# A change to a kernel

A Trainium2 kernel in Tile for eight cores. Each change is traced through the code before it is run; then its result is given, and at the end why.

## The inputs

From the reference program:

~~~python
D_MODEL = 2048
BATCH = 1
SEQ = 256
DEPTH = 1
CHUNK = 64
Q_BLOCK = 128
FOX_HEADS = 8
FOX_HEAD_DIM = 128
DIFF_HEADS = 8
DIFF_QK_DIM = 64
DIFF_HEAD_DIM = 2 * DIFF_QK_DIM
ROPE_DIM = DIFF_QK_DIM // 4
ROPE_THETA = 500000.0
D_FF = 5504
CONV_WIDTH = 3
EPS = 1e-6
NEG_INF = -1e30
FOX_W = FOX_HEADS * FOX_HEAD_DIM
DIFF_W = DIFF_HEADS * DIFF_HEAD_DIM
MIX_W = FOX_W + DIFF_W
IN_COLS = 3 * FOX_W + FOX_HEADS + 3 * DIFF_W
kernel_name = "hybrid_fox_diffattn_convffn"
_drawn_inputs = setup_float32
def setup_float32(seed: int = 0) -> dict:
    key = jax.random.key(0)
    ks = jax.random.split(key, 20)
    f32 = jnp.float32
    nrm = lambda k, shape, s: jax.random.normal(k, shape, f32) * s
    gain = lambda k, shape: 1.0 + 0.02 * jax.random.normal(k, shape, f32)
    return {
        "x": jax.random.normal(ks[0], (BATCH, SEQ, D_MODEL), f32),
        "norm1_g": gain(ks[1], (DEPTH, D_MODEL)),
        "w_in": nrm(ks[2], (DEPTH, D_MODEL, IN_COLS), D_MODEL ** -0.5),
        "b_forget": 3.0 + 0.5 * jax.random.normal(ks[3], (DEPTH, FOX_HEADS), f32),
        "fox_q_g": gain(ks[4], (DEPTH, FOX_HEAD_DIM)),
        "fox_k_g": gain(ks[5], (DEPTH, FOX_HEAD_DIM)),
        "diff_q_g": gain(ks[6], (DEPTH, DIFF_QK_DIM)),
        "diff_k_g": gain(ks[7], (DEPTH, DIFF_QK_DIM)),
        "lam_q1": nrm(ks[8], (DEPTH, DIFF_QK_DIM), 0.1),
        "lam_k1": nrm(ks[9], (DEPTH, DIFF_QK_DIM), 0.1),
        "lam_q2": nrm(ks[10], (DEPTH, DIFF_QK_DIM), 0.1),
        "lam_k2": nrm(ks[11], (DEPTH, DIFF_QK_DIM), 0.1),
        "diff_subln_g": gain(ks[12], (DEPTH, DIFF_HEAD_DIM)),
        "w_out": nrm(ks[13], (DEPTH, MIX_W, D_MODEL), MIX_W ** -0.5),
        "norm2_g": gain(ks[14], (DEPTH, D_MODEL)),
        "w_up": nrm(ks[15], (DEPTH, D_MODEL, 2 * D_FF), D_MODEL ** -0.5),
        "conv_w": nrm(ks[16], (DEPTH, CONV_WIDTH, 2 * D_FF), CONV_WIDTH ** -0.5),
        "conv_b": nrm(ks[17], (DEPTH, 2 * D_FF), 0.02),
        "w_down": nrm(ks[18], (DEPTH, D_FF, D_MODEL), D_FF ** -0.5),
    }
def setup_float32(seed=0):
    import zlib
    import numpy as np
    out = dict(_drawn_inputs(seed))
    spreads = {}
    factors = {'norm1_g': 2.754,
     'fox_q_g': 8.0,
     'fox_k_g': 8.0,
     'diff_q_g': 4.749,
     'diff_k_g': 5.14,
     'lam_k1': 8.0,
     'lam_q2': 8.0,
     'diff_subln_g': 5.8,
     'norm2_g': 4.179,
     'conv_b': 4.385}
    for name, (base, spread) in spreads.items():
        noise = np.random.default_rng([zlib.crc32(name.encode()), seed]).standard_normal(out[name].shape)
        drawn = base * np.exp(spread * noise) if base else spread * noise
        out[name] = __import__('jax').numpy.asarray(drawn.astype(out[name].dtype))
    for name, factor in factors.items():
        out[name] = (out[name] * factor).astype(out[name].dtype)
    return out
def setup_inputs():
    return {k: jnp.asarray(v).astype(jnp.bfloat16) for k, v in setup_float32(0).items()}
~~~

## The kernel

This version passes the check below.

~~~python
import numpy as np
import ml_dtypes
import concourse.bass as bass
from concourse import mybir
F32 = mybir.dt.float32
BF = mybir.dt.bfloat16
HF = mybir.dt.float16
ALU = mybir.AluOpType
ACTF = mybir.ActivationFunctionType
AX = mybir.AxisListType
ET = mybir.EngineType
GROUP = [list(range(8))]
EPS = 1e-6
S8 = ("core_a", "core_b", "hbm")
def input_shard_spec():
    return {
        "w_out": (None, None, S8),
        "w_down": (None, None, S8),
        "norm2_g": (None, S8),
    }
NF = 48
def _tables():
    cf = np.zeros((2, 128, NF), np.float32)
    cb = np.zeros((2, 128, 256), np.float32)
    p = np.arange(128)
    inv = 500000.0 ** (-np.arange(0, 16, 2, dtype=np.float32) / np.float32(16))
    for t in range(2):
        fox = 1.0 if t == 0 else 0.0
        nm = np.zeros(128) if t == 0 else ((p % 64) < 16).astype(np.float32)
        cf[t, :, 0] = fox
        cf[t, :, 1] = 1 - fox
        cf[t, :, 2] = fox * 128 ** -0.5
        cf[t, :, 3] = (1 - fox) * 64 ** -0.5
        cf[t, :, 4] = 1.0 if t == 0 else (p < 64)
        cf[t, :, 5] = 0.0 if t == 0 else (p >= 64)
        cf[t, :, 6] = (1 / 128 if t == 0 else 1 / 64) ** 0.5
        cf[t, :, 7] = EPS
        cf[t, :, 8] = nm
        cf[t, :, 9] = 1 - nm
        cf[t, :, 10] = -0.5 * (1 - fox)
        cf[t, :, 11] = 1.0
        for b in range(2):
            ang = (p + 128 * b).astype(np.float32)[:, None] * inv[None, :]
            cf[t, :, 16 + 16 * b : 24 + 16 * b] = np.cos(ang) if t else 1.0
            cf[t, :, 24 + 16 * b : 32 + 16 * b] = np.sin(ang) if t else 0.0
        cf[t, :, 12] = -fox
        ok = (p[None, :] <= p[:, None]) if t == 0 else ((p[None, :] // 64) <= (p[:, None] // 64))
        m = np.where(ok, 0.0, -1e30)
        cb[t, :, 0:128] = m
        cb[t, :, 128:256] = -fox * (p[:, None] <= p[None, :])
    return cf, cb.astype(ml_dtypes.bfloat16), np.eye(128, dtype=ml_dtypes.bfloat16), np.eye(128, dtype=np.float16)
def _pb(ap, n):
    return ap[0:1, :].broadcast_to([128, n])
def kernel(tc, ins, outs):
    nc = tc.nc
    V, A, P, T, SP = nc.vector, nc.scalar, nc.gpsimd, nc.tensor, nc.sync
    x, w_in, w_out = ins["x"], ins["w_in"], ins["w_out"]
    w_up, w_down, out = ins["w_up"], ins["w_down"], outs[0]
    cf_np, cb_np, id_np, idh_np = _tables()
    cf_d = nc.inline_tensor(cf_np, name="cfconst")
    cb_d = nc.inline_tensor(cb_np, name="cbconst")
    id_d = nc.inline_tensor(id_np, name="idconst")
    idh_d = nc.inline_tensor(idh_np, name="idhconst")
    def rsq(dst, src, eps, scale=-0.5):
        A.activation(dst, src, ACTF.Ln, bias=eps)
        return A.activation(dst, dst, ACTF.Exp, scale=scale)
    def sync_after(inst, prev):
        tc.add_manual_dep(inst, prev.name, mybir.DependencyInfo(mybir.DependencyClass.Sync, mybir.DependencyReason.DATA), reason="pace")
    with tc.sbuf_pool(name="sb", bufs=1) as sb, tc.tile_pool(name="ps", bufs=2, space=bass.MemoryType.PSUM) as ps:
        def st(shape, dt, name):
            return sb.tile(shape, dt, name=name)
        def pst(shape, dt, tag):
            return ps.tile(shape, dt, tag=tag, name="ps" + tag, bufs={"v": 1, "x": 1}.get(tag, 2))
        pid = SP.partition_id()
        ty = pid // 4
        jj = pid % 4
        ident = st([128, 128], BF, "ident")
        identh = st([128, 128], HF, "identh")
        g1r = st([16, 128], BF, "g1r")
        g2r = st([2, 128], BF, "g2r")
        A.dma_start(out=ident[:], in_=id_d[:, :])
        A.dma_start(out=g1r[:], in_=ins["norm1_g"][0, :].rearrange("(k p) -> k p", p=128))
        xs = sb.tile([128, 2, 2048], BF, name="xs", tag="xs")
        wq = sb.tile([128, 16, 512], BF, name="wq", tag="wq")
        wv = st([128, 16, 256], BF, "wv")
        wz = st([128, 16, 2], BF, "wz")
        cf = st([128, NF], F32, "cf")
        cb = st([128, 256], BF, "cb")
        qoff = ty * 3080 + jj * 256
        def wsl(k0, kn, off, n):
            return w_in[0, k0 * 128 : (k0 + kn) * 128, bass.ds(off, n)].rearrange("(k p) c -> p k c", p=128)
        def ldw(k0, kn, j):
            dst = wq[:, k0 : k0 + kn, 256 * j : 256 * j + 256] if j < 2 else wv[:, k0 : k0 + kn, :]
            SP.dma_start(out=dst, in_=wsl(k0, kn, qoff + 1024 * j, 256))
        SP.dma_start(out=xs[:, 0, 0:1024], in_=x[0, 0:128, 0:1024])
        SP.dma_start(out=xs[:, 0, 1024:2048], in_=x[0, 0:128, 1024:2048])
        for c in range(4):
            ldw(4 * c, 4, 0)
            ldw(4 * c, 4, 1)
            if c == 1:
                SP.dma_start(out=cf[:], in_=cf_d[bass.ds(ty, 1), :, :].rearrange("a p f -> (a p) f"))
        SP.dma_start(out=wz[:], in_=wsl(0, 16, jj * 2 + 3072, 2))
        bfr = st([128, 2], BF, "bfr")
        SP.dma_start(out=bfr[:], in_=_pb(ins["b_forget"][:, bass.ds(jj * 2, 2)], 2))
        for c in range(2):
            SP.dma_start(out=xs[:, 1, 1024 * c : 1024 * c + 1024], in_=x[0, 128:256, 1024 * c : 1024 * c + 1024])
        SP.dma_start(out=identh[:], in_=idh_d[:, :])
        ldw(0, 8, 2)
        SP.dma_start(out=cb[:], in_=cb_d[bass.ds(ty, 1), :, :].rearrange("a p f -> (a p) f"))
        ldw(8, 8, 2)
        prow = st([1, 640], BF, "prow")
        def ldrow(lst):
            for nm, o, n in lst:
                P.dma_start(out=prow[:, o : o + n], in_=ins[nm][0:1, :])
        ldrow([("fox_q_g", 0, 128), ("fox_k_g", 128, 128), ("diff_q_g", 256, 64), ("diff_k_g", 320, 64)])
        ldrow([("lam_q1", 384, 64), ("lam_k1", 448, 64), ("lam_q2", 512, 64), ("lam_k2", 576, 64)])
        subr = st([128, 1], BF, "subr")
        P.dma_start(out=subr[:], in_=ins["diff_subln_g"][0, :].rearrange("(p o) -> p o", o=1))
        P.dma_start(out=g2r[:], in_=ins["norm2_g"][0, :].rearrange("(k p) -> k p", p=128))
        xo = st([128, 2, 256], BF, "xo")
        SP.dma_start(out=xo[:], in_=x[0, :, bass.ds(pid * 256, 256)].rearrange("(b p) c -> p b c", p=128))
        wo = st([128, 16, 256], BF, "wo")
        pace = []
        def paced(out_, in_, depth=3):
            i = SP.dma_start(out=out_, in_=in_)
            if len(pace) >= depth:
                sync_after(_ins(i), _ins(pace[-depth]))
            pace.append(i)
        for c in range(4):
            paced(wo[:, 4 * c : 4 * c + 4], w_out[0, 512 * c : 512 * c + 512, :].rearrange("(k p) c -> p k c", p=128))
        wu = st([128, 16, 1376], BF, "wu")
        goff = pid * 688
        cvr = st([11, 4, 128], BF, "cvr")
        V.memset(cvr[:], 0.0)
        def ldu(c0, c1):
            for g in range(2):
                for c in range(4):
                    paced(wu[:, 4 * c : 4 * c + 4, 688 * g + c0 : 688 * g + c1],
                          w_up[0, 512 * c : 512 * c + 512, bass.ds(goff + 5504 * g + c0, c1 - c0)].rearrange("(k p) c -> p k c", p=128))
        ldu(0, 256)
        for g in range(2):
            o = goff + 5504 * g
            SP.dma_start(out=cvr[5 * g : 5 * g + 5, 0:3, :], in_=ins["conv_w"][0, :, bass.ds(o, 640)].rearrange("j (i p) -> i j p", p=128))
            SP.dma_start(out=cvr[5 * g : 5 * g + 5, 3, :], in_=ins["conv_b"][0, bass.ds(o, 640)].rearrange("(i p) -> i p", p=128))
            SP.dma_start(out=cvr[10:11, 0:3, 64 * g : 64 * g + 48], in_=ins["conv_w"][0:1, :, bass.ds(o + 640, 48)])
            SP.dma_start(out=cvr[10:11, 3, 64 * g : 64 * g + 48], in_=ins["conv_b"][0:1, bass.ds(o + 640, 48)])
        ldu(256, 512)
        ldu(512, 688)
        wd = st([128, 8, 6, 256], BF, "wd")
        for r in range(8):
            paced(wd[:, r, 0:5], w_down[0, r * 688 : r * 688 + 640, :].rearrange("(k p) c -> p k c", p=128))
        paced(wd[0:48, :, 5, :], w_down[0].rearrange("(r q) c -> q r c", q=688)[640:688])
        A.preload_act_table_set("natural_log_exp_and_others")
        fl, dl, ffs, dds, m0, m1, ssc, epc, nmc, omc, mhd, one, nfx = (cf[:, i : i + 1] for i in range(13))
        onesb = st([128, 128], BF, "onesb")
        V.memset(onesb[:], 1.0)
        onef = st([1, 1], F32, "onef")
        V.memset(onef[:], 1.0)
        def warm(n):
            w = pst([128, 512], F32, "v")
            for _ in range(n):
                T.matmul(w[:, 0:256], wrm[:, 0:128], wrm[:], start=True, stop=True)
        gt = st([128, 18], F32, "gt")
        wrm = st([128, 256], BF, "wrm")
        V.memset(wrm[:], 0.0)
        junk = st([128, 2048], BF, "junk")
        ssp = st([128, 2, 4], F32, "ssp")
        ssx = st([128, 2], F32, "ssx")
        r1 = st([128, 2], F32, "r1")
        epr = st([128, 2], F32, "epr")
        epe = st([128, 1], F32, "epe")
        V.memset(epe[:], EPS)
        cco = st([128, 2], F32, "cco")
        V.memset(cco[:], 1.0)
        xT = st([128, 16, 256], HF, "xT")
        G = st([128, 2, 128], F32, "G")
        gcol = st([128, 4], F32, "gcol")
        CC = st([128, 2, 2, 16], HF, "CC")
        SS = st([128, 2, 2, 16], HF, "SS")
        Gr = st([128, 2, 16], F32, "Gr")
        gsub = st([128, 1], F32, "gsub")
        U = st([128, 128], F32, "U")
        kT = st([128, 2, 256], HF, "kT")
        vS = st([128, 2, 256], HF, "vS")
        lf = st([128, 2, 2], F32, "lf")
        Ms = [[st([128, 8, 128], HF, f"M{b}{h}") for h in range(2)] for b in range(2)]
        Xs = [[st([128, 8, 128], HF, f"X{b}{h}") for h in range(2)] for b in range(2)]
        x1 = [st([128, 2, 128], HF, f"x1{b}") for b in range(2)]
        R2 = [st([128, 128], F32, f"R2{b}") for b in range(2)]
        vb = st([128, 6, 2, 258], BF, "vb")
        cvf = st([128, 4, 11], F32, "cvf")
        wl = st([128, 16, 112], BF, "wl")
        act = [[st([128, 2, 128], BF, f"act{b}{g}") for g in range(3)] for b in range(2)]
        ATw = sb.tile([128, 4, 8, 2, 128], BF, name="ATw", tag="wq")
        ATx = [st([128, 8, 2, 128], BF, f"ATx{g}") for g in range(2)]
        AT = [[ATw[:, g] for g in range(3)], [ATw[:, 3], ATx[0][:], ATx[1][:]]]
        fs = [st([128, 256], BF, f"fs{b}") for b in range(2)]
        fax = sb.tile([128, 2, 2048], BF, name="fax", tag="xs")
        P.memset(vb[:, :, :, 0:2], 0.0)
        P.memset(wl[:, :, 48:64], 0.0)
        for b in range(2):
            P.memset(act[b][2][:], 0.0)
        xpt = {}
        def xpose(b, c):
            xpt[b, c] = pst([128, 4, 128], BF, "s" if b and c < 2 else "t")
            for k in range(4):
                T.transpose(xpt[b, c][:, k], xs[:, b, (4 * c + k) * 128 : (4 * c + k + 1) * 128], ident[:])
        def xcopy(b, p, eng):
            src = xpt[b, p // 2][:, 2 * (p % 2) : 2 * (p % 2) + 2]
            ts = slice(b * 128, b * 128 + 128)
            if eng == "V":
                V.tensor_tensor(xT[:, 2 * p : 2 * p + 2, ts], src, gt[:, 2 * p : 2 * p + 2].unsqueeze(2).broadcast_to([128, 2, 128]), ALU.mult)
            else:
                for k in range(2):
                    A.activation(xT[:, 2 * p + k, ts], src[:, k], ACTF.Copy, scale=gt[:, 2 * p + k : 2 * p + k + 1])
        def ssq(b, c, n):
            w = 2048 // n
            A.activation(junk[:, c * w : (c + 1) * w], xs[:, b, c * w : (c + 1) * w], ACTF.Square, scale=2048 ** -0.5, accum_out=ssp[:, b, c : c + 1])
        def ssqfin(b, n):
            V.tensor_reduce(ssx[:, b : b + 1], ssp[:, b, 0:n], AX.X, ALU.add)
            rsq(r1[:, b : b + 1], ssx[:, b : b + 1], epe[:])
            V.tensor_scalar(epr[:, b : b + 1], ssx[:, b : b + 1], EPS, EPS, ALU.add, ALU.mult)
        qks = [pst([128, 512], F32, "a") for _ in range(2)]
        def qkp(b, k0, k1):
            for k in range(k0, k1):
                T.matmul(qks[b][:], xT[:, k, b * 128 : (b + 1) * 128], wq[:, k], start=(k == 0), stop=(k == 15))
        def gains():
            pg = pst([128, 384], F32, "s")
            T.matmul(pg[:], onesb[0:1, :], prow[:, 0:384], start=True, stop=True)
            for j in range(2):
                s_f, s_d = (ffs, dds) if j == 0 else (fl, dl)
                V.tensor_scalar(G[:, j].rearrange("p (a b) -> p a b", a=2), pg[:, 256 + 64 * j : 320 + 64 * j].unsqueeze(1).broadcast_to([128, 2, 64]), s_d, None, ALU.mult)
                V.scalar_tensor_tensor(G[:, j], pg[:, 128 * j : 128 * j + 128], s_f, G[:, j], ALU.mult, ALU.add)
            V.tensor_scalar(Gr[:], G[:, :, 0:16], dl, fl, ALU.mult, ALU.add)
            for b in range(2):
                cs = cf[:, 16 + 16 * b : 24 + 16 * b].unsqueeze(1).broadcast_to([128, 2, 8])
                sn = cf[:, 24 + 16 * b : 32 + 16 * b].unsqueeze(1).broadcast_to([128, 2, 8])
                for hh in range(2):
                    P.tensor_tensor(CC[:, b, :, 8 * hh : 8 * hh + 8], Gr[:, :, 8 * hh : 8 * hh + 8], cs, ALU.mult)
                    P.tensor_tensor(SS[:, b, :, 8 * hh : 8 * hh + 8], Gr[:, :, 8 * hh : 8 * hh + 8], sn, ALU.mult)
            P.tensor_copy(out=U[:], in_=cb[:, 128:256])
            P.tensor_scalar(gsub[:], subr[:], 0.8, dl, ALU.mult, ALU.mult)
            P.tensor_scalar(gsub[:], gsub[:], fl, None, ALU.add)
        def gains_col():
            pt = pst([128, 2], F32, "s")
            for j in range(2):
                T.matmul(pt[:, j : j + 1], G[0:1, j], onef[:], start=(j == 0), stop=True, skip_group_check=True)
            V.tensor_scalar(gcol[:, 0:2], pt[:], omc, nmc, ALU.mult, ALU.add)
            V.tensor_scalar(gcol[:, 2:3], gcol[:, 0:1], m0, None, ALU.mult)
            V.tensor_scalar(gcol[:, 3:4], gcol[:, 0:1], m1, None, ALU.mult)
        ls = st([128, 4], F32, "ls")
        lp = st([128, 2, 64], F32, "lp")
        nl = st([128, 1], F32, "nl")
        def lam_a():
            pl = pst([128, 4, 64], F32, "x")
            T.matmul(pl[:], onesb[0:1, :], prow[:, 384:640].rearrange("p (a b) -> p a b", a=4), start=True, stop=True)
            V.tensor_copy(out=lp[:], in_=pl[:, 0:4:2])
            V.tensor_tensor(lp[:], lp[:], pl[:, 1:4:2], ALU.mult)
            V.tensor_reduce(ls[:, 0:2], lp[:], AX.X, ALU.add)
        def lam_b():
            A.activation(ls[:, 2:4], ls[:, 0:2], ACTF.Exp)
        def lam_c():
            V.scalar_tensor_tensor(nl[:], ls[:, 3:4], -0.2, ls[:, 2:3], ALU.add, ALU.subtract)
            V.tensor_scalar(cco[:, 1:2], nl[:], dl, None, ALU.mult)
        class Blk:
            pass
        B_ = [Blk(), Blk()]
        for b in range(2):
            z = B_[b]
            z.sq = st([128, 512], F32, f"sq{b}")
            z.ss = st([128, 8], F32, f"ss{b}")
            z.se = st([128, 8], F32, f"se{b}")
            z.y = st([128, 512], HF, f"y{b}")
            z.t1 = st([128, 2, 4, 16], HF, f"t1{b}")
            z.t2 = st([128, 2, 4, 16], HF, f"t2{b}")
            z.z = st([128, 2], F32, f"z{b}")
            z.za = st([128, 2], F32, f"za{b}")
            z.qm = st([128, 2, 2, 128], HF, f"qm{b}")
            z.pr = st([128, 2, 2, 128 * (b + 1)], HF, f"pr{b}")
            z.mx = st([128, 4], F32, f"mx{b}")
            z.sm = st([128, 4], F32, f"sm{b}")
            z.dg = st([128, 4, 128], HF, f"dg{b}")
            z.aT = st([128, 2, b + 1, 128], HF, f"aT{b}")
            z.so = st([128, 2, 128], BF, f"so{b}")
            z.rs = st([128, 2, 128], F32, f"rs{b}")
            z.mo = st([128, 2, 128], HF, f"mo{b}")
            z.xg = st([128, 2, 128], HF, f"xg{b}")
            z.sx = st([128, 2, 128], BF, f"sx{b}")
            z.srow = st([1, 128], BF, f"srow{b}")
            z.sall = st([1, 8, 128], BF, f"sall{b}")
            z.s = [None, None]
            z.o = [None, None]
            z.xp = [None, None]
        def sqs(b):
            z = B_[b]
            for j in range(2):
                js = slice(256 * j, 256 * j + 256)
                A.activation(z.sq[:, js], qks[b][:, js], ACTF.Square, scale=ssc)
                V.tensor_reduce(z.ss[:, 4 * j : 4 * j + 4], z.sq[:, js].rearrange("p (g d) -> p g d", d=64), AX.X, ALU.add)
            sv, sev = (t[:].rearrange("p (g c) -> p g c", c=2) for t in (z.ss, z.se))
            for c in range(2):
                V.scalar_tensor_tensor(sev[:, :, c], sv[:, :, 1 - c], fl, sv[:, :, c], ALU.mult, ALU.add)
        def ses(b):
            rsq(B_[b].se[:], B_[b].se[:], epr[:, b : b + 1])
        def ynorm(b):
            z = B_[b]
            for j in range(2):
                js = slice(256 * j, 256 * j + 256)
                V.tensor_tensor(z.y[:, js].rearrange("p (g d) -> p g d", d=64), qks[b][:, js].rearrange("p (g d) -> p g d", d=64),
                                z.se[:, 4 * j : 4 * j + 4].unsqueeze(2).broadcast_to([128, 4, 64]), ALU.mult)
            yv = z.y[:].rearrange("p (j g d) -> p j g d", j=2, d=64)
            bc = lambda t: t[:, b].unsqueeze(2).broadcast_to([128, 2, 4, 16])
            V.tensor_tensor(z.t1[:], yv[:, :, :, 0:16], bc(CC), ALU.mult)
            V.tensor_tensor(z.t2[:], yv[:, :, :, 0:16], bc(SS), ALU.mult)
            V.tensor_tensor(yv[:, :, :, 0:8], z.t1[:, :, :, 0:8], z.t2[:, :, :, 8:16], ALU.subtract)
            V.tensor_tensor(yv[:, :, :, 8:16], z.t1[:, :, :, 8:16], z.t2[:, :, :, 0:8], ALU.add)
        pvs = [None, None]
        def vp(b, k0, k1):
            if k0 == 0:
                pvs[b] = pst([128, 256], F32, "v")
            for k in range(k0, k1):
                T.matmul(pvs[b][:], xT[:, k, b * 128 : (b + 1) * 128], wv[:, k], start=(k == 0), stop=(k == 15))
        def vcopy(b):
            A.activation(vS[:, b], pvs[b][:], ACTF.Copy, scale=r1[:, b : b + 1])
        def zp(b):
            z = B_[b]
            z.pz = pst([128, 2], F32, "x")
            for k in range(16):
                T.matmul(z.pz[:], xT[:, k, b * 128 : (b + 1) * 128], wz[:, k], start=(k == 0), stop=(k == 15))
        def zv(b):
            z = B_[b]
            V.scalar_tensor_tensor(z.z[:], z.pz[:], r1[:, b : b + 1], bfr[:], ALU.mult, ALU.add)
            V.scalar_tensor_tensor(z.za[:], z.z[:], -1.0, z.z[:], ALU.mult, ALU.min)
        def za(b):
            z = B_[b]
            A.activation(z.za[:], z.za[:], ACTF.Exp)
            A.activation(z.za[:], z.za[:], ACTF.Ln, bias=one)
        def zf(b):
            z = B_[b]
            V.scalar_tensor_tensor(lf[:, b], z.z[:], 0.0, z.za[:], ALU.min, ALU.subtract)
        def ytr(b):
            z = B_[b]
            z.ptk = pst([128, 2, 128], HF, "t")
            z.ptq = pst([128, 2, 128], HF, "t")
            for i in (2, 3, 0, 1):
                T.transpose((z.ptk if i > 1 else z.ptq)[:, i % 2], z.y[:, i * 128 : (i + 1) * 128], identh[:])
        def qkm(b):
            z = B_[b]
            A.activation(kT[:, :, b * 128 : (b + 1) * 128], z.ptk[:], ACTF.Copy, scale=gcol[:, 1:2])
            V.tensor_scalar(z.qm[:, 0], z.ptq[:], gcol[:, 2:3], None, ALU.mult)
            V.tensor_scalar(z.qm[:, 1], z.ptq[:], gcol[:, 3:4], None, ALU.mult)
        def scores(b, h):
            z = B_[b]
            kn = 128 * (b + 1)
            s = z.s[h] = pst([128, 2, kn], F32, "s")
            T.matmul(s[:, 0, 0:128], lf[:, 0, h : h + 1].broadcast_to([128, 128]), U[:], start=True, stop=False, skip_group_check=True)
            if b:
                T.matmul(s[:, 0, 128:256], lf[:, 0, h : h + 1].broadcast_to([128, 128]), nfx.broadcast_to([128, 128]), start=False, stop=False, skip_group_check=True)
                T.matmul(s[:, 0, 128:256], lf[:, 1, h : h + 1].broadcast_to([128, 128]), U[:], start=False, stop=False, skip_group_check=True)
            for c in range(2):
                T.matmul(s[:, c], z.qm[:, c, h], kT[:, h, 0:kn], start=False, stop=False, skip_group_check=True)
            T.matmul(s[:, :, kn - 128 : kn], ident[:], cb[:, 0:128].unsqueeze(1).broadcast_to([128, 2, 128]), start=False, stop=True, skip_group_check=True)
        def smax(b, h):
            z = B_[b]
            V.tensor_reduce(z.mx[:, 2 * h : 2 * h + 2], z.s[h][:], AX.X, ALU.max, negate=True)
        def sexp(b, h):
            z = B_[b]
            for c in range(2):
                i = 2 * h + c
                A.activation(z.pr[:, h, c], z.s[h][:, c], ACTF.Exp, bias=z.mx[:, i : i + 1], accum_out=z.sm[:, i : i + 1])
        def sdiag(b, h):
            z = B_[b]
            hs = slice(2 * h, 2 * h + 2)
            V.reciprocal(z.sm[:, hs], z.sm[:, hs])
            V.tensor_tensor(z.sm[:, hs], z.sm[:, hs], cco[:], ALU.mult)
            for c in range(2):
                i = 2 * h + c
                V.tensor_scalar(z.dg[:, i], identh[:], z.sm[:, i : i + 1], None, ALU.mult)
        def pam(b, h):
            z = B_[b]
            z.pa = pst([128, b + 1, 128], F32, "x")
            for kb in range(b + 1):
                for c in range(2):
                    T.matmul(z.pa[:, kb], z.pr[:, h, c, kb * 128 : (kb + 1) * 128], z.dg[:, 2 * h + c], start=(c == 0), stop=(c == 1), skip_group_check=True)
            A.activation(z.aT[:, h], z.pa[:], ACTF.Copy)
        def av(b, h):
            z = B_[b]
            z.o[h] = pst([128, 128], F32, "s")
            for kb in range(b + 1):
                T.matmul(z.o[h][:], vS[:, kb, h * 128 : (h + 1) * 128], z.aT[:, h, kb], start=(kb == 0), stop=(kb == b))
            A.activation(z.so[:, h], z.o[h][:], ACTF.Square, scale=128 ** -0.5)
        def pn(b, h):
            z = B_[b]
            pn_ = pst([128, 128], F32, "t")
            T.matmul(pn_[:], onesb[:], z.so[:, h], start=True, stop=True)
            A.activation(z.rs[:, h], pn_[:], ACTF.Ln, bias=epc)
            A.activation(z.rs[:, h], z.rs[:, h], ACTF.Exp, scale=mhd)
            V.scalar_tensor_tensor(z.mo[:, h], z.o[h][:], gsub[:], z.rs[:, h], ALU.mult, ALU.mult)
            gather(Ms[b][h], z.mo[:, h], f"m{b}{h}")
        def op_half(b, kk, h):
            z = B_[b]
            cs = slice(kk * 128, (kk + 1) * 128)
            if h == 0:
                z.xp[kk] = pst([128, 128], F32, "xs"[kk])
                T.matmul(z.xp[kk][:], xo[:, b, cs], ident[:], start=True, stop=False)
            for r in range(8):
                T.matmul(z.xp[kk][:], wo[:, 2 * r + h, cs], Ms[b][h][:, r], start=False, stop=(h == 1 and r == 7))
        def op_send(b, kk):
            z = B_[b]
            V.tensor_scalar(z.xg[:, kk], z.xp[kk][:], gt[:, 16 + kk : 17 + kk], None, ALU.mult)
            gather(Xs[b][kk], z.xg[:, kk], f"x{b}{kk}")
            A.activation(z.sx[:, kk], z.xp[kk][:], ACTF.Square, scale=2048 ** -0.5)
        def op_sum(b):
            z = B_[b]
            sp_ = pst([1, 128], F32, "t")
            for kk in range(2):
                T.matmul(sp_[:], onesb[:, 0:1], z.sx[:, kk], start=(kk == 0), stop=(kk == 1))
            A.activation(z.srow[:], sp_[:], ACTF.Copy)
            gather(z.sall, z.srow[:], f"s{b}")
            for kk in range(2):
                V.tensor_copy(out=x1[b][:, kk], in_=z.xp[kk][:])
        def op_r2(b):
            rp = pst([128, 128], F32, "t")
            for r in range(8):
                T.matmul(rp[:], onesb[0:1, :], B_[b].sall[:, r], start=(r == 0), stop=(r == 7))
            rsq(R2[b][:], rp[:], epc)
        us = {}
        uc = [0]
        def up_mm(b, i, g, j0=0, j1=16):
            key = (b, i)
            if key not in us:
                uc[0] += 1
                us[key] = pst([128, 2, 128], F32, "aav"[uc[0] % 3])
            u = us[key]
            M = 128 if i < 5 else 112
            for j in range(j0, j1):
                k = 2 * (j % 8) + j // 8
                w = wl[:, k] if i == 5 else wu[:, k, 688 * g + i * 128 : 688 * g + i * 128 + 128]
                T.matmul(u[0:M, g], w, Xs[b][j // 8][:, j % 8], start=(j == 0), stop=(j == 15), skip_group_check=True)
        c3s = {}
        def conv(b, i):
            u = us[b, i]
            t0 = 2 + b * 128
            if i < 5:
                V.tensor_tensor(vb[:, i, :, t0 : t0 + 128], u[:], R2[b][:].unsqueeze(1).broadcast_to([128, 2, 128]), ALU.mult)
                parts = [(vb[:, i, g], i + 5 * g, 128) for g in range(2)]
            else:
                V.tensor_tensor(vb[0:112, 5, 0, t0 : t0 + 128], u[0:112, 0], R2[b][0:112], ALU.mult)
                parts = [(vb[0:112, 5, 0], 10, 112)]
            c1s = []
            for src, ci, M in parts:
                c1 = sb.tile([128, 128], F32, name="c1", bufs=4)
                A.activation(c1[0:M], src[:, t0 : t0 + 128], ACTF.Identity, scale=cvf[0:M, 2, ci : ci + 1], bias=cvf[0:M, 3, ci : ci + 1])
                c1s.append(c1)
            res = []
            for (src, ci, M), c1 in zip(parts, c1s):
                c2 = sb.tile([128, 128], F32, name="c2", bufs=3)
                V.scalar_tensor_tensor(c2[0:M], src[:, t0 - 1 : t0 + 127], cvf[0:M, 1, ci : ci + 1], c1[0:M], ALU.mult, ALU.add)
                c3 = sb.tile([128, 128], BF, name="c3", bufs=16)
                V.scalar_tensor_tensor(c3[0:M], src[:, t0 - 2 : t0 + 126], cvf[0:M, 0, ci : ci + 1], c2[0:M], ALU.mult, ALU.add)
                res.append(c3)
            c3s[b, i] = res
        def glu(b, i):
            dst = act[b][i // 2][:, i % 2]
            sg = sb.tile([128, 128], BF, name="sg", bufs=3)
            if i < 5:
                cg, cv_ = c3s[b, i]
                A.activation(sg[:], cg[:], ACTF.Silu)
                V.tensor_tensor(dst, sg[:], cv_[:], ALU.mult)
            else:
                (cg,) = c3s[b, i]
                vl = sb.tile([128, 128], BF, name="vl")
                A.activation(sg[0:48], cg[0:48], ACTF.Silu)
                A.activation(vl[0:48], cg[64:112], ACTF.Copy)
                V.tensor_tensor(dst[0:48], sg[0:48], vl[0:48], ALU.mult)
        def send_act(b, g):
            gather(AT[b][g], act[b][g][:], f"a{b}{g}", "R p n f -> S p R n f")
        def down(b, gorder):
            ov = out[0, b * 128 : (b + 1) * 128, :].rearrange("p (r f) -> p r f", r=8)
            halves = [(0, 256)] if b == 0 else [(0, 128), (128, 256)]
            for hi, (c0, c1) in enumerate(halves):
                d = pst([128, c1 - c0], F32, "s")
                for kk in range(c0 // 128, c1 // 128):
                    T.matmul(d[:, kk * 128 - c0 : (kk + 1) * 128 - c0], x1[b][:, kk], identh[:], start=(kk * 128 == c0), stop=False, skip_group_check=True)
                for gi, g in enumerate(gorder):
                    for n in range(2):
                        i = 2 * g + n
                        K = 128 if i < 5 else 48
                        for r in range(8):
                            T.matmul(d[:], AT[b][g][0:K, r, n], wd[0:K, r, i, c0:c1], start=False, stop=(gi == 2 and n == 1 and r == 7), skip_group_check=True)
                V.tensor_copy(out=fs[b][:, c0:c1], in_=d[:])
                fa = fax[:, b, 8 * c0 : 8 * c1].rearrange("p (r f) -> p r f", r=8)
                gather(fa, fs[b][:, c0:c1], f"f{b}{hi}")
                SP.dma_start(out=ov[:, :, c0:c1], in_=fa)
        def gather(dst, src, stream, pat="R p f -> S p R f"):
            with tc.collective(replica_groups=GROUP, shared_outs=[dst[:]], sems=1, stream=stream) as cc:
                inc = cc.remote_dma_broadcast_einops(dst[:], src, remote_sem=cc.sems[0], repeat=pat)
                cc.wait_inc(cc.sems[0], inc, acquire=[dst[:]])
        def prep_conv():
            pt = pst([128, 4, 12], BF, "t")
            for j in range(4):
                T.transpose(pt[:, j, 0:11], cvr[:, j], ident[0:11, 0:11])
            V.tensor_copy(out=cvf[:], in_=pt[:, :, 0:11])
            for g in range(2):
                P.tensor_copy(out=wl[:, :, 64 * g : 64 * g + 48], in_=wu[:, :, 688 * g + 640 : 688 * g + 688])
        with tc.manual_schedule(engines={ET.PE, ET.Activation, ET.DVE}):
            warm(12)
            pt = pst([128, 16], BF, "t")
            T.transpose(pt[:], g1r[:], ident[0:16, 0:16])
            V.tensor_copy(out=gt[:, 0:16], in_=pt[:])
            ssq(0, 0, 2)
            ssq(0, 1, 2)
            for c in range(2):
                xpose(0, c)
                xcopy(0, 2 * c, "V")
                xcopy(0, 2 * c + 1, "V")
            warm(6)
            qkp(0, 0, 4)
            for c in range(2, 4):
                xpose(0, c)
                xcopy(0, 2 * c, "V")
                xcopy(0, 2 * c + 1, "V")
            warm(4)
            qkp(0, 4, 8)
            ssqfin(0, 2)
            gains()
            warm(6)
            qkp(0, 8, 12)
            gains_col()
            warm(6)
            qkp(0, 12, 16)
            sqs(0)
            zp(0)
            zv(0)
            ses(0)
            za(0)
            lam_a()
            xpose(1, 0)
            xpose(1, 1)
            ynorm(0)
            zf(0)
            xcopy(1, 0, "V")
            xcopy(1, 2, "A")
            xcopy(1, 3, "A")
            warm(14)
            lam_b()
            lam_c()
            ytr(0)
            xcopy(1, 1, "V")
            qkm(0)
            ssq(1, 0, 4)
            vp(0, 0, 8)
            scores(0, 0)
            scores(0, 1)
            xpose(1, 2)
            xpose(1, 3)
            vp(0, 8, 16)
            smax(0, 0)
            smax(0, 1)
            sexp(0, 0)
            sexp(0, 1)
            xcopy(1, 4, "V")
            vcopy(0)
            sdiag(0, 0)
            pam(0, 0)
            qkp(1, 0, 4)
            sdiag(0, 1)
            xcopy(1, 5, "V")
            xcopy(1, 6, "V")
            xcopy(1, 7, "V")
            pam(0, 1)
            av(0, 0)
            qkp(1, 4, 6)
            pn(0, 0)
            av(0, 1)
            qkp(1, 6, 8)
            pn(0, 1)
            pt = pst([128, 2], BF, "t")
            T.transpose(pt[:], g2r[:], ident[0:2, 0:2])
            V.tensor_copy(out=gt[:, 16:18], in_=pt[:])
            for c in range(1, 4):
                ssq(1, c, 4)
            ssqfin(1, 4)
            qkp(1, 8, 16)
            zp(1)
            sqs(1)
            zv(1)
            ses(1)
            za(1)
            ynorm(1)
            zf(1)
            vp(1, 0, 16)
            vcopy(1)
            op_half(0, 0, 0)
            op_half(0, 1, 0)
            ytr(1)
            qkm(1)
            op_half(0, 0, 1)
            op_send(0, 0)
            op_half(0, 1, 1)
            op_send(0, 1)
            op_sum(0)
            scores(1, 0)
            smax(1, 0)
            sexp(1, 0)
            scores(1, 1)
            prep_conv()
            smax(1, 1)
            sdiag(1, 0)
            sexp(1, 1)
            op_r2(0)
            sdiag(1, 1)
            up_mm(0, 0, 0, 0, 8)
            up_mm(0, 0, 0, 8, 16)
            up_mm(0, 0, 1)
            pam(1, 0)
            conv(0, 0)
            pam(1, 1)
            up_mm(0, 1, 0)
            av(1, 0)
            av(1, 1)
            up_mm(0, 1, 1, 0, 8)
            pn(1, 0)
            pn(1, 1)
            up_mm(0, 1, 1, 8, 16)
            conv(0, 1)
            for i in (2, 3):
                for g in range(2):
                    up_mm(0, i, g)
                conv(0, i)
            op_half(1, 0, 0)
            op_half(1, 0, 1)
            op_send(1, 0)
            op_half(1, 1, 0)
            op_half(1, 1, 1)
            op_send(1, 1)
            up_mm(0, 4, 0)
            op_sum(1)
            up_mm(0, 4, 1)
            conv(0, 4)
            up_mm(0, 5, 0)
            op_r2(1)
            conv(0, 5)
            up_mm(1, 5, 0)
            for i in range(6):
                glu(0, i)
                if i % 2:
                    send_act(0, i // 2)
            conv(1, 5)
            glu(1, 5)
            for i in (4, 0, 1, 2, 3):
                for g in range(2):
                    up_mm(1, i, g)
                conv(1, i)
                glu(1, i)
                if i in (4, 1, 3):
                    send_act(1, i // 2)
            down(0, [0, 1, 2])
            down(1, [2, 0, 1])
def _ins(i):
    return i.ins if hasattr(i, "ins") else i
~~~

## The check

Each version is built for the chip and then run in the instruction-level simulator with its race detector on. The run must end, and the outputs must be finite and agree with the reference within bounds. A version can fail by a data race, a semaphore race, a deadlock, NaN or inf, wrong values, a read of memory that it has not written, or a refusal by the build. The simulator fills memory that was never written with NaN and refuses most reads of bytes that still belong to an earlier tile. Tile gives a tile its slot at its first write; tiles of one tag take their slots in the order in which the code first writes them, while other ready work may be reordered; a deadlock over slots is found when the kernel is built.

## Change 1, to the kernel above

~~~diff
--- before.py
+++ after.py
@@ -117,6 +117,15 @@
         subr = st([128, 1], BF, "subr")
         P.dma_start(out=subr[:], in_=ins["diff_subln_g"][0, :].rearrange("(p o) -> p o", o=1))
         P.dma_start(out=g2r[:], in_=ins["norm2_g"][0, :].rearrange("(k p) -> k p", p=128))
+        cvr = st([11, 4, 128], BF, "cvr")
+        V.memset(cvr[:], 0.0)
+        goffp = P.partition_id() * 688
+        for g in range(2):
+            o = goffp + 5504 * g
+            P.dma_start(out=cvr[5 * g : 5 * g + 5, 0:3, :], in_=ins["conv_w"][0, :, bass.ds(o, 640)].rearrange("j (i p) -> i j p", p=128))
+            P.dma_start(out=cvr[5 * g : 5 * g + 5, 3, :], in_=ins["conv_b"][0, bass.ds(o, 640)].rearrange("(i p) -> i p", p=128))
+            P.dma_start(out=cvr[10:11, 0:3, 64 * g : 64 * g + 48], in_=ins["conv_w"][0:1, :, bass.ds(o + 640, 48)])
+            P.dma_start(out=cvr[10:11, 3, 64 * g : 64 * g + 48], in_=ins["conv_b"][0:1, bass.ds(o + 640, 48)])
         xo = st([128, 2, 256], BF, "xo")
         SP.dma_start(out=xo[:], in_=x[0, :, bass.ds(pid * 256, 256)].rearrange("(b p) c -> p b c", p=128))
         wo = st([128, 16, 256], BF, "wo")
@@ -130,20 +139,12 @@
             paced(wo[:, 4 * c : 4 * c + 4], w_out[0, 512 * c : 512 * c + 512, :].rearrange("(k p) c -> p k c", p=128))
         wu = st([128, 16, 1376], BF, "wu")
         goff = pid * 688
-        cvr = st([11, 4, 128], BF, "cvr")
-        V.memset(cvr[:], 0.0)
         def ldu(c0, c1):
             for g in range(2):
                 for c in range(4):
                     paced(wu[:, 4 * c : 4 * c + 4, 688 * g + c0 : 688 * g + c1],
                           w_up[0, 512 * c : 512 * c + 512, bass.ds(goff + 5504 * g + c0, c1 - c0)].rearrange("(k p) c -> p k c", p=128))
         ldu(0, 256)
-        for g in range(2):
-            o = goff + 5504 * g
-            SP.dma_start(out=cvr[5 * g : 5 * g + 5, 0:3, :], in_=ins["conv_w"][0, :, bass.ds(o, 640)].rearrange("j (i p) -> i j p", p=128))
-            SP.dma_start(out=cvr[5 * g : 5 * g + 5, 3, :], in_=ins["conv_b"][0, bass.ds(o, 640)].rearrange("(i p) -> i p", p=128))
-            SP.dma_start(out=cvr[10:11, 0:3, 64 * g : 64 * g + 48], in_=ins["conv_w"][0:1, :, bass.ds(o + 640, 48)])
-            SP.dma_start(out=cvr[10:11, 3, 64 * g : 64 * g + 48], in_=ins["conv_b"][0:1, bass.ds(o + 640, 48)])
         ldu(256, 512)
         ldu(512, 688)
         wd = st([128, 8, 6, 256], BF, "wd")
@@ -389,11 +390,14 @@
             for kb in range(b + 1):
                 T.matmul(z.o[h][:], vS[:, kb, h * 128 : (h + 1) * 128], z.aT[:, h, kb], start=(kb == 0), stop=(kb == b))
             A.activation(z.so[:, h], z.o[h][:], ACTF.Square, scale=128 ** -0.5)
-        def pn(b, h):
-            z = B_[b]
-            pn_ = pst([128, 128], F32, "t")
-            T.matmul(pn_[:], onesb[:], z.so[:, h], start=True, stop=True)
-            A.activation(z.rs[:, h], pn_[:], ACTF.Ln, bias=epc)
+        def pnm(b, h):
+            z = B_[b]
+            z.pn = getattr(z, "pn", [None, None])
+            z.pn[h] = pst([128, 128], F32, "t")
+            T.matmul(z.pn[h][:], onesb[:], z.so[:, h], start=True, stop=True)
+            A.activation(z.rs[:, h], z.pn[h][:], ACTF.Ln, bias=epc)
+        def pnf(b, h):
+            z = B_[b]
             A.activation(z.rs[:, h], z.rs[:, h], ACTF.Exp, scale=mhd)
             V.scalar_tensor_tensor(z.mo[:, h], z.o[h][:], gsub[:], z.rs[:, h], ALU.mult, ALU.mult)
             gather(Ms[b][h], z.mo[:, h], f"m{b}{h}")
@@ -410,6 +414,7 @@
             V.tensor_scalar(z.xg[:, kk], z.xp[kk][:], gt[:, 16 + kk : 17 + kk], None, ALU.mult)
             gather(Xs[b][kk], z.xg[:, kk], f"x{b}{kk}")
             A.activation(z.sx[:, kk], z.xp[kk][:], ACTF.Square, scale=2048 ** -0.5)
+            V.tensor_copy(out=x1[b][:, kk], in_=z.xp[kk][:])
         def op_sum(b):
             z = B_[b]
             sp_ = pst([1, 128], F32, "t")
@@ -417,8 +422,6 @@
                 T.matmul(sp_[:], onesb[:, 0:1], z.sx[:, kk], start=(kk == 0), stop=(kk == 1))
             A.activation(z.srow[:], sp_[:], ACTF.Copy)
             gather(z.sall, z.srow[:], f"s{b}")
-            for kk in range(2):
-                V.tensor_copy(out=x1[b][:, kk], in_=z.xp[kk][:])
         def op_r2(b):
             rp = pst([128, 128], F32, "t")
             for r in range(8):
@@ -524,17 +527,16 @@
             qkp(0, 4, 8)
             ssqfin(0, 2)
             gains()
-            warm(6)
+            warm(4)
             qkp(0, 8, 12)
-            gains_col()
-            warm(6)
+            warm(2)
             qkp(0, 12, 16)
             sqs(0)
             zp(0)
+            gains_col()
+            ses(0)
             zv(0)
-            ses(0)
             za(0)
-            lam_a()
             xpose(1, 0)
             xpose(1, 1)
             ynorm(0)
@@ -542,9 +544,7 @@
             xcopy(1, 0, "V")
             xcopy(1, 2, "A")
             xcopy(1, 3, "A")
-            warm(14)
-            lam_b()
-            lam_c()
+            warm(8)
             ytr(0)
             xcopy(1, 1, "V")
             qkm(0)
@@ -552,29 +552,35 @@
             vp(0, 0, 8)
             scores(0, 0)
             scores(0, 1)
+            lam_a()
             xpose(1, 2)
             xpose(1, 3)
             vp(0, 8, 16)
             smax(0, 0)
+            lam_b()
             smax(0, 1)
             sexp(0, 0)
+            lam_c()
             sexp(0, 1)
             xcopy(1, 4, "V")
             vcopy(0)
             sdiag(0, 0)
             pam(0, 0)
-            qkp(1, 0, 4)
+            qkp(1, 0, 2)
             sdiag(0, 1)
             xcopy(1, 5, "V")
             xcopy(1, 6, "V")
             xcopy(1, 7, "V")
             pam(0, 1)
             av(0, 0)
-            qkp(1, 4, 6)
-            pn(0, 0)
+            qkp(1, 2, 3)
             av(0, 1)
-            qkp(1, 6, 8)
-            pn(0, 1)
+            pnm(0, 0)
+            qkp(1, 3, 4)
+            pnm(0, 1)
+            pnf(0, 0)
+            pnf(0, 1)
+            qkp(1, 4, 8)
             pt = pst([128, 2], BF, "t")
             T.transpose(pt[:], g2r[:], ident[0:2, 0:2])
             V.tensor_copy(out=gt[:, 16:18], in_=pt[:])
@@ -582,80 +588,90 @@
                 ssq(1, c, 4)
             ssqfin(1, 4)
             qkp(1, 8, 16)
-            zp(1)
             sqs(1)
-            zv(1)
-            ses(1)
-            za(1)
-            ynorm(1)
-            zf(1)
-            vp(1, 0, 16)
-            vcopy(1)
             op_half(0, 0, 0)
             op_half(0, 1, 0)
-            ytr(1)
-            qkm(1)
             op_half(0, 0, 1)
             op_send(0, 0)
             op_half(0, 1, 1)
             op_send(0, 1)
+            zp(1)
+            ses(1)
+            zv(1)
+            za(1)
+            vp(1, 0, 8)
             op_sum(0)
+            vp(1, 8, 16)
+            ynorm(1)
+            zf(1)
+            vcopy(1)
+            ytr(1)
+            qkm(1)
+            op_r2(0)
             scores(1, 0)
+            up_mm(0, 0, 0, 0, 8)
             smax(1, 0)
+            scores(1, 1)
+            up_mm(0, 0, 0, 8, 16)
+            prep_conv()
             sexp(1, 0)
-            scores(1, 1)
-            prep_conv()
             smax(1, 1)
             sdiag(1, 0)
             sexp(1, 1)
-            op_r2(0)
-            sdiag(1, 1)
-            up_mm(0, 0, 0, 0, 8)
-            up_mm(0, 0, 0, 8, 16)
             up_mm(0, 0, 1)
             pam(1, 0)
+            sdiag(1, 1)
             conv(0, 0)
+            up_mm(0, 1, 0)
             pam(1, 1)
-            up_mm(0, 1, 0)
             av(1, 0)
+            up_mm(0, 1, 1, 0, 8)
             av(1, 1)
-            up_mm(0, 1, 1, 0, 8)
-            pn(1, 0)
-            pn(1, 1)
+            pnm(1, 0)
+            pnm(1, 1)
             up_mm(0, 1, 1, 8, 16)
+            pnf(1, 0)
+            pnf(1, 1)
             conv(0, 1)
-            for i in (2, 3):
-                for g in range(2):
-                    up_mm(0, i, g)
-                conv(0, i)
+            up_mm(0, 2, 0)
+            up_mm(0, 2, 1)
+            conv(0, 2)
             op_half(1, 0, 0)
+            op_half(1, 1, 0)
             op_half(1, 0, 1)
             op_send(1, 0)
-            op_half(1, 1, 0)
             op_half(1, 1, 1)
             op_send(1, 1)
-            up_mm(0, 4, 0)
+            up_mm(0, 3, 0)
             op_sum(1)
-            up_mm(0, 4, 1)
-            conv(0, 4)
-            up_mm(0, 5, 0)
+            up_mm(0, 3, 1)
+            conv(0, 3)
+            up_mm(1, 0, 0)
             op_r2(1)
-            conv(0, 5)
-            up_mm(1, 5, 0)
-            for i in range(6):
+            up_mm(1, 0, 1)
+            conv(1, 0)
+            for i in range(4):
                 glu(0, i)
                 if i % 2:
                     send_act(0, i // 2)
-            conv(1, 5)
-            glu(1, 5)
-            for i in (4, 0, 1, 2, 3):
-                for g in range(2):
-                    up_mm(1, i, g)
+            glu(1, 0)
+            for i in (1, 2, 3):
+                up_mm(1, i, 0)
+                up_mm(1, i, 1)
                 conv(1, i)
                 glu(1, i)
-                if i in (4, 1, 3):
+                if i in (1, 3):
                     send_act(1, i // 2)
+            for b in range(2):
+                up_mm(b, 5, 0)
+                conv(b, 5)
+                glu(b, 5)
+                up_mm(b, 4, 0)
+                up_mm(b, 4, 1)
+                conv(b, 4)
+                glu(b, 4)
+                send_act(b, 2)
             down(0, [0, 1, 2])
-            down(1, [2, 0, 1])
+            down(1, [0, 1, 2])
 def _ins(i):
     return i.ins if hasattr(i, "ins") else i
~~~

### Trace

1. The diff, in its order.
   - `cvr`, its memset and its eight loads move from SP to the Pool queue, with offset `goffp` from `P.partition_id()`.
   - `pn` splits into `pnm` (tag t, Ln) and `pnf` (Exp, multiply, gather m).
   - The `x1` copies of `z.xp[kk]` move from `op_sum` into `op_send`.
   - The block-0 prologue gets shorter `warm` calls. `gains_col` moves after `zp(0)` (tag s), `ses` goes before `zv`, and `lam_a/b/c` move after the scores (tag x).
   - `qkp(1,…)` is split differently around `av`/`pnm`/`pnf`.
   - In block 1, `op_half(0,…)` comes before `zp(1)` (tags x, s, t, v), and `op_r2(0)` and `up_mm(0,0,0)` are interleaved with the scores.
   - The tail has a new (b,i) order for `up_mm`/`conv`/`glu`/`send_act` (tags a, v; c1, c2, c3), and `down(1)` takes [0,1,2].

2. `cvr`. Does a load run before its memset, or use a register of another engine? `V.memset(cvr[:], 0.0)` is written before the loads, so Tile orders the overlapping writes. `goffp` is made on Pool and used only in `P.dma_start`; `goff` stays on SP. The largest offset is 7·688+5504+640 = 10960, plus 48 = 11008 = 2·5504, inside `conv_w`. The destinations are rows 0–4, 5–9, and row 10 at columns 0–47 and 64–111, all disjoint. The loads neither cast nor transpose in the crossbar, and the Trainium skill's DMA page places plain loads from GpSimd on the software path. The tile's size is unchanged. The first reader is `T.transpose(pt[:, j, 0:11], cvr[:, j], …)` in `prep_conv`, far later.

3. `pnm`/`pnf`. Is `z.pn` lost on the second call? `getattr(z, "pn", [None, None])` returns the stored list from then on. Act runs Ln(0), Ln(1), Exp(0), Exp(1) on separate `z.rs[:, h]`, and `pnf` reads `z.o[h]`, not `z.pn`. Both o tiles occupy the two s slots until V's multiply. The next s writer in block 0 is `op_half(0,1,0)`, which comes after `pnf(0,0)`. V's multiply waits for nothing later on PE.

4. `x1` move. Tag x has one slot. `z.xp[0]` of block 0 takes it, and the next writer is `zp(1)`. Had the copy remained in `op_sum(0)`, which now comes after `zp(1)`, would V's `zv(1)` and that copy have crossed? The question closes because `op_send` now holds `V.tensor_copy(out=x1[b][:, kk], in_=z.xp[kk][:])`. The readers of xp[0] are the V scaling, the A Square and the V copy, all ahead of `zv(1)`, and PE has finished `op_half(0,0,1)` by then. `op_sum` reads only `z.sx`. A and V reading one bank is the collision the skill's PSUM page warns of; both reads are of the same tile, so Tile serializes them.

5. Full x sequence: pz0, pl, pa(0,0), pa(0,1), xp[0] of block 0, pz1, pa(1,0), pa(1,1), xp[0] of block 1. Releases: V `zv(0)`, V `lam_a`, A copy, A copy, `op_send(0,0)`, V `zv(1)`, A copy, A copy, `op_send(1,0)`. Each precedes the next writer's dependents in its engine's order.

6. `lam_c`. Does `sdiag(0,0)` read `cco` too early? V order is `lam_a`, `smax(0,0)`, `smax(0,1)`, `lam_c`, `xcopy(1,4)`, `sdiag(0,0)`. Act has `lam_b` before `sexp(0,0)` and needs only `lam_a`. `cco[:, 1:2]` is therefore written before its reader, and no cycle forms.

7. Tag s, two slots: pg, gains_col pt, xpose(1,0), xpose(1,1), scores(0,0), scores(0,1), o(0,0), o(0,1), xp[1]b0, scores(1,0), scores(1,1), o(1,0), o(1,1), xp[1]b1, d0, d1a, d1b.
   - scores(0,0) needs V `xcopy(1,1)` or A `xcopy(1,3)`, whichever frees its slot first; each is before `qkm(0)` on its engine.
   - xp[1]b0 needs `pnf(0,0)`, and scores(1,0) needs `pnf(0,1)`.
   - scores(1,1) needs xp[1]b0 free, which `op_send(0,1)` does.
   - xp[1]b1 needs `pnf(1,0)`, which precedes `conv(0,1)` on V.
   - d1a needs `op_send(1,1)`.
   
   Does any releaser lie behind its waiter? None does.

8. Tag t, two slots, from ytr(0): ptk, ptq, xpose(1,2), xpose(1,3), pn(0,0), pn(0,1), g2 pt, sp0, ptk1, ptq1, rp0, prep pt, pn(1,0), pn(1,1), sp1, rp1. pn(0,0) needs V `xcopy(1,4)` and `(1,5)`, pn(0,1) needs `(1,6)` and `(1,7)`; V does these before `pnf(0,0)`. ptq1 needs A's `srow` copy, which is ahead of `vcopy(1)` on A. rp0 needs A's `kT` copy, written before `op_r2(0)`. prep pt needs V's `qm` writes of `qkm(1)`, ahead of the `cvf` copy.

9. Tags a and v. By `"aav"[uc % 3]`, (0,0)a, (0,1)v, (0,2)a, (0,3)a, (1,0)v, (1,1)a, (1,2)a, (1,3)v, (0,5)a, (0,4)a, (1,5)v, (1,4)a.
   - (0,0) takes qks[0]'s slot, freed by `ynorm(0)`; (0,2) takes qks[1]'s, freed by `ynorm(1)`.
   - (0,1) needs `vcopy(1)`, issued on A earlier; (1,0) needs `conv(0,1)`.
   - (0,3) needs `conv(0,0)`, (1,1) needs `conv(0,2)`, (1,4) needs `conv(0,5)`.
   
   Apart from `vcopy(1)`, which is on A, all of these are earlier on V.

10. Conv halo and c3. `conv(1,i)` reads `vb` columns 128 and 129, written by `conv(0,i)`. Is any i reversed? For 0–3, block 0 is first; for 5 and 4 the `for b in range(2)` loop runs block 0 first. `R2[1]` comes from `op_r2(1)` before `conv(1,0)`. The peak of live c3 is four convs of block 0 plus `conv(1,0)`: 10 of 16.

11. GLU and gathers. `send_act(b,2)` follows `glu(b,5)` and `glu(b,4)`; slots 0 and 1 of `act[b][2]` are both written, and rows 48–127 of slot 1 were memset and are unread because K = 48. The order of sends becomes a00, a01, a10, a11, a02, a12, the same on all cores, each with its own stream. `ATw` reuses `wq`; its last read is `qkp(1,8,16)`, before a00.

12. `down(1,[0,1,2])`. The first matmul is the x1 one with `kk * 128 == c0`; the final has gi==2, n==1, r==7. All three groups are used once, with index `i = 2 * g + n` matched to `wd`. The sum only changes in order.

13. `gains_col` later: `gcol` is first read in `qkm(0)`, after it on V. The `ses`/`zv` swap touches separate tiles. `op_r2(0)` waits for gather s0, sent by `op_sum(0)` earlier on every core, so PE waits for nothing behind itself.

14. Weighing. The riskiest new access is `zp(1)` reusing the single x slot after `op_half(0,0,…)`; the moved `V.tensor_copy(out=x1[b][:, kk], …)` in `op_send` closes it. What remains is the dynamic Pool load of `cvr`, which nothing printed forbids. The forecast is a pass.

Verdict before the run: it passes the check (chance of passing: 85 in 100).

### Result

The version passed the check.

## Why change 1 passed

A near version deadlocked:

~~~text
concourse.bass_interp.DeadlockException: Deadlock detected!
Tile psx_669 (needed by I-670, InstMatmult from kernel.py::330) is waiting for a slot of tag 'x' of pool 'ps' (bufs=1); all of that tag's slots are held by psx_619.
If the tiles on a line above must be live at the same time, raise bufs= for their tag or give some of them another tag.
Core 0, ins I-671, InstMatmult from kernel.py::330 deadlocked waiting for instruction I-670, InstMatmult from kernel.py::330 to start in instruction I-671
Core 0, ins I-672, InstMatmult from kernel.py::330 deadlocked waiting for instruction I-671, InstMatmult from kernel.py::330 to start in instruction I-672
[cut]
~~~

From that version to this one:

~~~diff
--- before.py
+++ after.py
@@ -415,4 +415,5 @@
             gather(Xs[b][kk], z.xg[:, kk], f"x{b}{kk}")
             A.activation(z.sx[:, kk], z.xp[kk][:], ACTF.Square, scale=2048 ** -0.5)
+            V.tensor_copy(out=x1[b][:, kk], in_=z.xp[kk][:])
         def op_sum(b):
             z = B_[b]
@@ -422,6 +423,4 @@
             A.activation(z.srow[:], sp_[:], ACTF.Copy)
             gather(z.sall, z.srow[:], f"s{b}")
-            for kk in range(2):
-                V.tensor_copy(out=x1[b][:, kk], in_=z.xp[kk][:])
         def op_r2(b):
             rp = pst([128, 128], F32, "t")
~~~

The riskiest spot is tag `x`, one slot under `bufs={"v": 1, "x": 1}`. The change puts `op_half(0, 0, 0)`, whose `z.xp[0]` takes that slot, ahead of `zp(1)`, whose `z.pz` needs it next. The slot frees only after the last reader of `z.xp[0]`. Here `V.tensor_copy(out=x1[b][:, kk], in_=z.xp[kk][:])` stands in `op_send`, and both `op_send(0, …)` calls precede `zp(1)` and `zv(1)`. All readers of `z.xp[0]` thus run without needing `zp(1)`.

The near version kept the copy in `op_sum`, called after `zv(1)`. Under `tc.manual_schedule` the vector engine keeps code order: the copy waits behind `zv(1)`, `zv(1)` waits for the matmuls of `zp(1)`, and those wait for the slot the copy must free. The message says `psx_669` waits on tag `x` held by `psx_619`, at line 330, which by the line numbers of the diffs is the matmul in `zp`. So `psx_669` is `z.pz` of block 1, since block 0's is the first tile of the tag and waits for none, and `psx_619` is the tile of `x` before it, `z.xp[0]` of block 0. The two versions differ only in the place of those copies.

In the kernel before the change, `zp(1)` stood before `op_half(0, 0, 0)`, and `pam(1, 0)`, the next user of `x`, came after `op_sum(0)`. The deciding rule, one slot freed only by the last use of its tile, here its last reader, comes from the code and the message.

The trace in hindsight. The forecast was right, by the real cause. Step 4 decided it: it asked whether the copy left in `op_sum(0)` would cross `zv(1)`, and closed this with the copy in `op_send`; step 5's order of `x` tiles agrees. Two side claims are false. Step 1 has the memset of `cvr` move from SP to the Pool queue with the loads; `V.memset(cvr[:], 0.0)` is on the vector engine in both versions and only stands earlier in the code. Step 11 says rows 48–127 of slot 1 "are unread because K = 48": `send_act` passes `act[b][g][:]` whole, so the gather reads and sends them; they are zeros from `P.memset(act[b][2][:], 0.0)`, and only the matmuls skip them. The `uc` tags and the 10 of 16 live c3 tiles recount correctly. The pass settles step 14's doubt about the Pool loads of `cvr` in the simulator; on a chip, not run.

To carry over. When a manually ordered schedule moves a user of a one-slot tag behind another tile, check that every reader of the earlier tile is issued ahead of any instruction that depends on the new one.
